# One modulated layer: chunked gated attention, pooled mixing, gated feed-forward

A Trainium2 kernel in Tile, and a series of changes to it. Each change is traced through the code, then its result is given.

The kernel keeps 512 latent and 256 context tokens feature-major on 128 partitions and runs one layer of width 1024. Weights stream through `wr` tiles and are split into a float32r high part and low part, so `mm3` forms each product from three matmuls; `Seven` replaces a blocked product by seven half-size ones. Four heads then run in a Python loop: `values`, `queries` and `keys` feed `attention`, whose output is normalised with `rst`, transposed in `turn` and combined with pooled and gated branches in `finish`. Meanwhile `late_mod` fills columns 16 to 47 of `mods`, one reduction each, which `lb` and `sc2` read before the feed-forward part. Tiles of one tag share a fixed number of slots, and the framework derives all semaphores from the recorded reads and writes of tiles.

## The inputs

The reference program's inputs, by name, type and shape:

~~~text
x: float32 [1, 512, 1024]
c: float32 [1, 1024]
ctx: float32 [1, 256, 1024]
c_ctx: float32 [1024]
norm_mix: float32 [1, 1024]
norm_ffn: float32 [1, 1024]
norm_final: float32 [1024]
w_ada: float32 [1, 1024, 6144]
b_ada: float32 [1, 6144]
w_in: float32 [1, 1024, 7184]
b_gates: float32 [1, 16]
conv_w: float32 [1, 3, 2048]
conv_b: float32 [1, 2048]
w_pool: float32 [1, 4, 256, 256]
pool_scale: float32 [1, 1024]
mh_gain: float32 [1, 1024]
w_out: float32 [1, 1024, 1024]
w_ffn_in: float32 [1, 1024, 5632]
w_ffn_out: float32 [1, 2816, 1024]
~~~

## The kernel

This version passes the check below. Parts that the changes do not touch are left out, as marked.

~~~python
import itertools
import math
from contextlib import ExitStack
import numpy as np
import concourse.bass as bass
import concourse.tile as tile
from concourse import mybir
from concourse._compat import with_exitstack
F32 = mybir.dt.float32
F32R = mybir.dt.float32r
AF = mybir.ActivationFunctionType
ALU = mybir.AluOpType
PSUM = bass.MemoryType.PSUM
DRAM = bass.MemoryType.DRAM
P = 128
D = 1024
KT = D // P
T = 512
TC = 256
NTOK = (T + TC) // P
H = 4
DH = 256
DFF = 2816
FT = DFF // P
EPS = 1e-6
NEG = -1.0e30
NG = 16
BUFS = {"a": 24, "tmp": 7, "kq": 7, "q": 4, "E": 6, "Sp": 10, "m": 7, "pm": 4, "act": 16, "x1": 8, "oh": 5, "ol": 5}
LINE = 256
NEXT = 48
WMAX = KT // 2 * (DH + NG)
PBW = 15 * 71
FIRST = (24, 40, 25, 41, 26, 42)
C_NM, C_NF, C_NFIN = 0, 8, 16
C_CW, C_CB = 24, 72
C_PS, C_MG, C_C, C_CC, C_BA = 88, 96, 104, 112, 120
NPAR = 168
U0, Q0, K0, O0, G5, G6 = 0, 8, 16, 24, 32, 40
WARM = (32, 2, 2, 2, 5)
NOSYNC = mybir.DependencyInfo(mybir.DependencyClass.NoSync, mybir.DependencyReason.DATA)
@with_exitstack
def layer_kernel(ctx: ExitStack, tc, xT, cT, w0, w1, wv0, wv, wada_a, wada_b, par, crow, bg, wpool,
                 wout, wffi, wffo, icnt, consts, out):
    nc = tc.nc
    V = nc.vector
    cnt = [0]
    pools, homes, stacks = {}, {}, {}
    def open_pool(name, tags, side="left"):
        st = ExitStack()
        p = st.enter_context(tc.tile_pool(name=name, bufs=1, side=side, reuse_waits="tile"))
        pools[name] = p
        for t in tags:
            homes[t] = p
        stacks[name] = st
    def close_pool(name):
        stacks.pop(name).close()
    def tl(tag, shape, dtype=F32, bufs=1, align=None):
        cnt[0] += 1
        return homes[tag].tile(shape, dtype, name=f"{tag}_{cnt[0]}", tag=tag, bufs=bufs, align_bytes=align)
    def S(tag, dtype=F32):
        return tl(tag, [P, T], dtype, BUFS[tag], LINE)
    ps = ctx.enter_context(tc.tile_pool(name="ps", bufs=4, space=PSUM))
    dram = ctx.enter_context(tc.tile_pool(name="dram", bufs=1, space=DRAM))
    def PS(tag="ps"):
        cnt[0] += 1
        return ps.tile([P, 512], F32, name=f"{tag}{cnt[0]}", tag=tag, bufs=4)
# ... lines 67 to 72 left out
    def small(shape, nm, dtype=F32, home="small"):
        return homes[home].tile(shape, dtype, name=nm, tag=nm, bufs=1)
    def tanh_half(out_, in_):
        nc.scalar.activation(out_, in_, AF.Tanh, scale=0.5)
    def gated(out_, t, x):
        V.scalar_tensor_tensor(out_, t, 1.0, x, ALU.add, ALU.mult)
    parm = small([P, NPAR], "parm")
    nc.sync.dma_start(parm, par)
    def pcol(base, j):
        return parm[:, base + j:base + j + 1]
    mhalf = small([P, 8], "mhalf")
    V.memset(mhalf, -0.5)
    sil = small([P, KT, 32], "sil")
    V.memset(sil, 0.0)
    warm = small([P, P], "warm", home="x")
    V.memset(warm, 0.0)
    sg, hc = small([P, 16], "sg"), small([P, 16], "hc")
    V.tensor_scalar(hc, parm[:, C_C:C_C + 16], 0.5, None, ALU.mult)
    tanh_half(sg, parm[:, C_C:C_C + 16])
    for j in range(2):
        gated(sil[:, :, j], sg[:, j * 8:(j + 1) * 8], hc[:, j * 8:(j + 1) * 8])
    bsc1 = small([P, KT], "bsc1")
    V.tensor_scalar(bsc1, parm[:, C_BA + 8:C_BA + 16], 1.0, None, ALU.add)
    bnf1 = small([P, KT], "bnf1")
    V.tensor_scalar(bnf1, parm[:, C_BA + 32:C_BA + 40], 1.0, None, ALU.add)
    half_ps = small([P, KT], "half_ps")
    V.tensor_scalar(half_ps, parm[:, C_PS:C_PS + KT], -0.5, None, ALU.mult)
    quarter_mg = small([P, KT], "quarter_mg")
    V.tensor_scalar(quarter_mg, parm[:, C_MG:C_MG + KT], 0.25, None, ALU.mult)
    x_sb, x_sb2 = [], []
    for k in range(0, KT, 2):
# ... lines 104 to 106 left out
        x_sb += [xx[:, :T], xx[:, T:]]
    ones = small([P, P], "ones")
    nc.gpsimd.memset(ones, 1.0)
    ident = small([P, P], "ident")
    nc.sync.dma_start(ident, consts[:, :P])
    wbank = PS("pat")
    def keep_warm(n, zero):
        for i in range(n):
            nc.tensor.matmul(wbank[:, :zero.shape[-1]], zero, zero, start=True, stop=True)
    keep_warm(WARM[0], warm)
    def wide(tag, bufs=2):
        return tl(tag, [P, D], F32R, bufs, LINE)
    def wload(src, n, dst=None, skip=0):
        raw = tl("wr", [P, WMAX], F32, 3)
        nc.sync.dma_start(raw[:, :n], src)
        if dst is None:
            wh, wl = (tl(t, [P, WMAX], F32R, 2, LINE)[:, skip:skip + n] for t in ("wh", "wl"))
            nc.scalar.copy(wh, raw[:, :n])
            V.tensor_sub(wl, raw[:, :n], wh.bitcast(F32))
            return [(wh[:, i * P:(i + 1) * P], wl[:, i * P:(i + 1) * P]) for i in range(n // P)], wh, wl
        if dst == "wide":
            h, l = (wide(t)[:, skip:skip + n] for t in ("gh", "gl"))
            split(raw[:, :n], h, l)
            return [(h[:, i * P:(i + 1) * P], l[:, i * P:(i + 1) * P]) for i in range(n // P)], None, None
        if isinstance(dst, str):
            dst = (dst, dst)
        parts = []
        for c in range(0, n, T):
            m = min(T, n - c)
            h, l = (S(t, F32R) for t in dst)
            nc.scalar.copy(h[:, :m], raw[:, c:c + m])
            V.tensor_sub(l[:, :m], raw[:, c:c + m], h[:, :m].bitcast(F32))
            parts += [(h[:, i * P:(i + 1) * P], l[:, i * P:(i + 1) * P]) for i in range(m // P)]
        return parts, None, None
    def split(src, h, l):
        nc.scalar.copy(h, src)
        V.tensor_sub(l, src, h.bitcast(F32))
        return h, l
    def tsplit(src, tag):
        return split(src, S(tag, F32R), S(tag, F32R))
    def mm3(dst, wparts, aparts, first=True, last=True, on=False):
        n = len(wparts)
        for i, ((wh, wl), (ah, al)) in enumerate(zip(wparts, aparts)):
            nc.tensor.matmul(dst, wh, ah, start=first and i == 0, stop=False, skip_group_check=on)
            nc.tensor.matmul(dst, wh, al, start=False, stop=False, skip_group_check=on)
            nc.tensor.matmul(dst, wl, ah, start=False, stop=last and i == n - 1, skip_group_check=on)
    def vload(src, n, i):
        _, wh, wl = wload(src[:, i * 4 * n:(i + 1) * 4 * n], 4 * n, skip=min(NEXT, WMAX - 4 * n))
        return [(wh[:, c * n:(c + 1) * n], wl[:, c * n:(c + 1) * n]) for c in range(4)]
    def kt(q, k):
        return tuple(t[:, k * TC:(k + 1) * TC] for t in q)
    def quarter(q):
        return [kt(q, k) for k in range(4)]
    def ptiles(h, l, o=0):
        return [(h[:, o + i * P:o + (i + 1) * P], l[:, o + i * P:o + (i + 1) * P]) for i in range(4)]
    banks = []
    class Seven:
        def __init__(self, src, ops):
            self.src, self.ops = src, ops
        def prepare(self, j):
            src = self.src(j)
            a = tl("wr", [P, WMAX], F32, 3)[:, :D]
            b = tl("ur", [P, D], F32, 2)
            nc.sync.dma_start(b, src[1])
            nc.sync.dma_start(a, src[0])
            a11, a12, a21, a22 = a[:, :T], a[:, T:], b[:, :T], b[:, T:]
            p = {}
            def direct(nm, w, dram=None):
                h, l = S("oh", F32R), S("ol", F32R)
                nc.scalar.copy(h, w)
                if dram is None:
                    V.tensor_sub(l, w, h.bitcast(F32))
                else:
                    nc.scalar.activation(l, w, AF.Copy, scale=-1.0)
                    nc.gpsimd.dma_start(l, dram, accum_op=ALU.add)
                p[nm] = ptiles(h, l)
            def summed(names, o, h, l):
                split(sg[:, o:o + D], h, l)
                for e, nm in enumerate(names):
                    p[nm] = ptiles(h, l, e * T)
# ... lines 187 to 193 left out
            yield
            direct("A12", a12, src[0][:, T:])
            yield
            V.tensor_add(s3, a11, a21)
            V.tensor_add(s4, s2, a12)
            yield
            summed(("S3", "S4"), D, *(tl(t, [P, WMAX], F32R, 2, LINE)[:, :D] for t in ("wh", "wl")))
            yield
            direct("A22", a22, src[1][:, T:])
            yield p
        def prepared(self, j):
            for p in self.prepare(j):
                pass
            return p
        def front(self, j, p):
# ... lines 209 to 215 left out
            nc.scalar.copy(q[:, :TC], w)
            yield
            mm3(x, p["S2"], ops["N2"], first=False, on=True)
            V.tensor_add(y, x, q[:, :TC])
            yield
            mm3(z, p["A12"], ops["B21"], first=False, on=True)
            s = S("tmp")
            self.first(s, z)
            yield p, x, y, q, s
        def back(self, j, p, x, y, q, s):
            self.begin(j)
            mm3(x, p["S3"], self.ops["T3"], first=False, on=True)
            V.tensor_add(q[:, TC:], x, q[:, :TC])
            yield
            mm3(y, p["S4"], self.ops["B22"], first=False, on=True)
            self.later(j, s, y, q)
            yield
            mm3(x, p["A22"], self.ops["T4"], first=False, on=True)
            self.done(j, s, x, q)
            yield
        def run(self, lo, hi, p=None):
            prev = None
            early = p is not None
            p = p or self.prepared(lo)
            for j in range(lo, hi + 1):
                f = self.front(j, p) if j < hi else None
                if early:
                    next(f)
                    next(f)
                if j + 1 < hi:
                    p = self.prepared(j + 1)
                b = self.back(j - 1, *prev) if prev else iter(())
                if f and not early:
                    next(f)
                    next(f)
                early = False
                next(b, None)
                if f:
                    next(f)
                next(b, None)
                if f:
                    prev = next(f)
                next(b, None)
    class SumSq:
        q = None
        def __init__(self, urgent=()):
            self.urgent = urgent
            self.n = {}
            self.last = {}
        def add(self, src, c):
            n = self.n[c.start] = self.n.get(c.start, 0) + 1
            if self.q is None:
                self.q = S("tmp")
            if n == 1:
                nc.scalar.activation(self.q[:, c], src, AF.Square)
                return
            sq = S("tmp")
# ... lines 273 to 287 left out
        def power(self, bank, n):
            sd = tl("rc", [P, 4], F32, 2)
            V.tensor_scalar(sd[:, :n], bank[:, :2 * n].rearrange("p (i w) -> p i w", w=2)[:, :, 0], 1.0 / D, EPS,
                            ALU.mult, ALU.add)
            nc.gpsimd.tensor_tensor(sd[:, :n], sd[:, :n], mhalf[:, :n], ALU.pow)
            return sd
        def rstd_rows(self, sd, c):
            n = (c.stop - c.start) // P
            bank = self.banks.pop(0) if self.banks else PS("pat" if self.free else "ps")
            for i in range(n):
                nc.tensor.matmul(bank[:, i * P:(i + 1) * P], sd[:, i:i + 1].broadcast_to([P, P]), ident, start=True, stop=True)
            return bank[:, :n * P]
        free = False
        banks = []
    ALL = slice(0, T)
    HALF = (slice(0, T // 2), slice(T // 2, T))
# ... lines 304 to 321 left out
    def mod_cols(k, rows):
        bank = PS()
        for w in range(2):
            nc.tensor.transpose(bank[:, w * P:(w + 1) * P], rows[:, w * P:(w + 1) * P], ident)
        both = tl("rc2", [P, 2, 2], F32, 2)
        V.tensor_reduce(both, bank[:, :2 * P].rearrange("p (w g j) -> p w j g", w=2, g=4)[:, :, 0:2, :],
                        mybir.AxisListType.X, ALU.add)
        V.tensor_scalar(shm[:, k, :], both[:, 0, :], pcol(C_BA, k), None, ALU.add)
        V.tensor_scalar(sm[:, k, :], both[:, 1, :], bsc1[:, k:k + 1], pcol(C_NM, k), ALU.add, ALU.mult)
    def modulate(src, r, scale, shift, h, l, between=None):
        t1 = S("tmp")
        t1 = t1[:, :src.shape[-1]]
# ... lines 334 to 364 left out
    def quarters(i):
        u, v = (x_sb2[e].rearrange("p (k t) -> p k t", k=2) for e in (i, 2 + i))
        return u[:, :, :TC], u[:, :, TC:], v[:, :, :TC], v[:, :, TC:]
    def sum_first(i):
        w11, w12, _, _ = quarters(i)
        V.tensor_sub(w11, w11, w12)
    def sum_rest(i):
        w11, w12, w21, w22 = quarters(i)
        V.tensor_sub(w12, w22, w12)
        V.scalar_tensor_tensor(w22, w11, -1.0, w22, ALU.mult, ALU.subtract)
        V.scalar_tensor_tensor(w21, w22, -1.0, w21, ALU.mult, ALU.subtract)
    def sum_split(i, e):
        h, l = (t[:, i * T:(i + 1) * T].rearrange("p (k t) -> p k t", k=2) for t in (N1, T3, T4, N2)[e])
        split(quarters(i)[e], h, l)
    def stage(k, r):
        n = len(FIRST) * P
        raw, wh, wl = tl("wr", [P, WMAX], F32, 3), tl("wh", [P, WMAX], F32R, 2, LINE), tl("wl", [P, WMAX], F32R, 2, LINE)
        nc.sync.dma_start(raw[:, :n], w0[k])
        nc.scalar.copy(wh[:, :n], raw[:, :n])
        aT.append(modulate(x_sb[k], r, sm[:, k, 0:1], shm[:, k, 0:1], S("a", F32R), S("a", F32R),
                           lambda: V.tensor_sub(wl[:, :n], raw[:, :n], wh[:, :n].bitcast(F32))))
        w_first.append([(wh[:, i * P:(i + 1) * P], wl[:, i * P:(i + 1) * P]) for i in range(len(FIRST))])
    def products(k, lo, hi, parts=((0, 0), (0, 1), (1, 0))):
        for i in range(lo, hi):
            for w, x in parts:
                nc.tensor.matmul(acc0[i], w_first[k][i][w], aT[k][x], start=k + w + x == 0, stop=k == KT - 1 and w == 1)
# ... lines 391 to 418 left out
    for k in range(KT):
# ... lines 420 to 427 left out
        if k < 4:
            nc.sync.dma_start(cxt[k], cT[:, k * 512:(k + 1) * 512])
            for e in range(2):
                stc.add(c_sb[2 * k + e], slice(0, TC))
        if k == 4:
            sd = stc.rstd_cols(slice(0, TC))
        if k == 5:
            nc.scalar.copy(rs_c[:, :TC], stc.rstd_rows(sd, slice(0, TC)))
        if k == KT - 2:
            wv_first = vload(wv0, DH + NG, 0)
        if k in (5, 6):
            ctx_quad(4 * (k - 5))
# ... lines 440 to 444 left out
    manual.__exit__(None, None, None)
    wv_first += vload(wv0, DH + NG, 1)
    acc0 = dict(zip(FIRST, acc0))
    close_pool("st")
    open_pool("g2", ("sg", "ur", "oh", "ol"))
    def conv_part(acc, n, j, dsts=None):
        y = S("tmp")
        nc.scalar.activation(y[:, :n], acc[:, :n], AF.Identity, bias=pcol(C_CB, j), scale=pcol(C_CW, 16 + j))
        V.scalar_tensor_tensor(y[:, 1:n], acc[:, 0:n - 1], pcol(C_CW, j), y[:, 1:n], ALU.mult, ALU.add)
        V.scalar_tensor_tensor(y[:, 0:n - 1], acc[:, 1:n], pcol(C_CW, 32 + j), y[:, 0:n - 1], ALU.mult, ALU.add)
        s = S("tmp")
        tanh_half(s[:, :n], y[:, :n])
        gated(y[:, :n], s[:, :n], y[:, :n])
        return split(y[:, :n], *dsts) if dsts else tsplit(y, "kq")
    def lat_tile(idx):
        if idx in acc0:
            return acc0[idx]
        acc = PS()
        mm3(acc, wload(w1[idx], D)[0], aT)
        return acc
    def crow_setup():
        t = tl("pb", [P, PBW], F32, 2)
        nc.sync.dma_start(crow_s, crow.broadcast_to([P, D]))
        tanh_half(t[:, :D], crow_s)
        gated(crow_s, t[:, :D], crow_s)
    def queries(h):
        return [conv_part(lat_tile(Q0 + 2 * h + dk), T, 2 * h + dk,
                          [tl("q", [P, T + NEXT], F32R, BUFS["q"], LINE)[:, NEXT:] for _ in range(2)]) for dk in range(2)]
    def keys(h):
        ks = []
        kch, kcl = S("kq", F32R), S("kq", F32R)
        for dk in range(2):
            w = wload(w1[K0 + 2 * h + dk], D, None if h else "Sp")[0]
            acc, acc2 = PS(), PS()
            mm3(acc[:, :TC], w, acT)
            mm3(acc2, w, aT)
            o = dk * TC
            ch, cl = conv_part(acc, TC, KT + 2 * h + dk, (kch[:, o:o + TC], kcl[:, o:o + TC]))
            lh, ll = conv_part(acc2, T, KT + 2 * h + dk)
            ks.append([(a[:, i * P:(i + 1) * P], b[:, i * P:(i + 1) * P])
                       for a, b, m in ((ch, cl, 2), (lh, ll, 4)) for i in range(m)])
        return ks
    def pooled(j):
        w = (2, 4, 8, 16)[j // 2]
        R, W0 = 8, 64
        lw, rw = w // 2, w // 2 - 1
        wid = W0 + lw + rw
        rl, rr = (lw, rw) if w <= 8 else (0, 0)
        def view(t, r, c):
            return t[:, :r * c].rearrange("p (r c) -> p r c", r=r)
        def pb(r, c):
            return view(tl("pb", [P, PBW], F32, 2), r, c)
        n = R + rl + rr
        A = view(tl("pa", [P, PBW]), n, wid)
        nc.gpsimd.memset(A, 0.0)
        nc.sync.dma_start(A[:, rl:rl + R, lw:lw + W0], ud[j].rearrange("p (r c) -> p r c", r=R))
        steps = [1] + [2 ** (i + 1) for i in range({2: 0, 4: 1, 8: 2, 16: 3}[w])]
        cur = A
        if w <= 8:
            for st in steps:
                B = pb(n - st, wid)
                V.tensor_add(B, cur[:, 0:n - st, :], cur[:, st:n, :])
                cur, n = B, n - st
        else:
            while n > 1:
                B = pb(n // 2, wid)
                V.tensor_add(B, cur[:, 0:n // 2, :], cur[:, n // 2:n, :])
                cur, n = B, n // 2
        cw = wid
        for st in steps:
            B = pb(n, cw - st)
            V.tensor_add(B, cur[:, :, 0:cw - st], cur[:, :, st:cw])
            cur, cw = B, cw - st
        ic = S("tmp")
        nc.sync.dma_start(ic, icnt[j // 2:j // 2 + 1, :].broadcast_to([P, T]))
        mean = S("tmp")
        m3 = mean.rearrange("p (r c) -> p r c", r=R)
        i3 = ic.rearrange("p (r c) -> p r c", r=R)
        V.tensor_mul(m3, cur if n == R else cur.broadcast_to([P, R, W0]), i3)
        V.tensor_sub(m3, m3, A[:, rl:rl + R, lw:lw + W0])
        return tsplit(mean, "pm")
    def pool_mix(g, pp):
        parts, _, _ = wload(wpool[g], 2 * DH)
        ys = []
        for e in range(2):
            acc = PS()
            mm3(acc, [parts[2 * i + e] for i in range(2)], pp)
            y1 = S("tmp")
            nc.scalar.activation(y1, acc, AF.Copy, scale=half_ps[:, 2 * g + e:2 * g + e + 1])
            ys.append(y1)
        return ys
    def tanh_tile(idx, tag):
        s = S(tag)
        tanh_half(s, lat_tile(idx))
        return s
    def mgate(j):
        s = tanh_tile(O0 + j, "m")
        V.tensor_scalar(s, s, 1.0, None, ALU.add)
        mgs[j] = s
        yield
        gated(s, tanh_tile(G6 + j, "tmp"), s)
        yield
    mgs = [None] * KT
    def mgate_all(j):
        for _ in mgate(j):
            pass
    late = iter(range(16, 48))
    def late_mod(n, behind):
        for i in itertools.islice(late, n):
            wa = tl("pb", [P, PBW], F32, 2)
            nc.sync.dma_start(wa[:, :D], wada_b[i])
            with tc.issue_after(behind.ins):
                V.scalar_tensor_tensor(wa[:, :D], wa[:, :D], 0.5, crow_s, ALU.mult, ALU.mult,
                                       accum_out=mods[:, i:i + 1])
    maskF, maskB = (small([P, P], n, home="gate") for n in ("maskF", "maskB"))
    for i, t in ((2, maskF), (3, maskB)):
        nc.sync.dma_start(t, consts[:, i * P:(i + 1) * P])
    cst = S("tmp")
    nc.sync.dma_start(cst, consts[:, 4 * P:8 * P])
    triU, triL, sel127, sel0 = (cst[:, i * P:(i + 1) * P] for i in range(4))
    def atok(i):
        src = acT if i < 2 else aT
        i -= 0 if i < 2 else 2
        return [(h[:, i * P:(i + 1) * P], l[:, i * P:(i + 1) * P]) for h, l in src]
    bgt = small([P, NG], "bgt", home="gate")
    nc.sync.dma_start(bgt, bg.broadcast_to([P, NG]))
    gif = small([P, 2, 2, 6, H], "gif", home="gate")
    def values(h, wp=None):
        n = DH + NG if h == 0 else DH
        if wp is None:
            wp = vload(wv[h - 1], n, 0) + vload(wv[h - 1], n, 1)
        vh = tl("vh", [P, NTOK, DH + 2], F32R)
        vl = tl("vl", [P, NTOK, DH + 2], F32R)
        nc.gpsimd.memset(vh[:, :, DH:DH + 1].bitcast(F32), 1.0)
        nc.gpsimd.memset(vh[:, :, DH + 1:DH + 2].bitcast(F32), 0.0)
        nc.gpsimd.memset(vl[:, :, DH:DH + 2].bitcast(F32), 0.0)
        accs = {}
        for i, half in ((2, 0), (3, 0), (4, 0), (2, 1), (3, 1), (4, 1), (5, 0), (5, 1), (0, 0), (0, 1), (1, 0), (1, 1)):
            if half == 0:
                accs[i] = PS()
            acc = accs[i]
            for kk in range(4 * half, 4 * half + 4):
                (wh, wl), (ah, al) = wp[kk], atok(i)[kk]
                nc.tensor.matmul(acc[:, :n], ah, wh, start=kk == 0, stop=False)
                nc.tensor.matmul(acc[:, :n], ah, wl, start=False, stop=False)
                nc.tensor.matmul(acc[:, :n], al, wh, start=False, stop=kk == KT - 1)
            if half == 0:
                continue
            if h == 0:
                gsrc = acc[:, DH:DH + NG].rearrange("p (d c h) -> p d c h", d=2, c=2)
                bsrc = bgt.rearrange("p (d c h) -> p d c h", d=2, c=2)
                for d, j in ((0, i), (1, 1 - i if i < 2 else 7 - i)):
                    V.tensor_add(gif[:, :, d, j, :], gsrc[:, d], bsrc[:, d])
            nc.scalar.copy(vh[:, i, :DH], acc[:, :DH])
            low = V.tensor_sub(vl[:, i, :DH], acc[:, :DH], vh[:, i, :DH].bitcast(F32))
            if h:
                late_mod(1, low)
        return vh, vl
    NGC = 2 * 6 * H
    def gates():
        def E(nm, shape=(P, 2, 6, H)):
            return small(list(shape), nm, home="gate")
        def flat(t):
            return t.rearrange("p d j h -> p (d j h)")
# ... lines 609 to 612 left out
        V.scalar_tensor_tensor(ab, gf, -1.0, gf, ALU.mult, ALU.max)
        nc.scalar.activation(u, ab, AF.Exp, scale=-1.0)
        V.tensor_scalar(w, u, 2.0, None, ALU.add)
        V.reciprocal(w, w)
        V.tensor_mul(w, w, u)
# ... lines 618 to 670 left out
        rd = dram.tile([32, P], F32, name="rd")
        nc.sync.dma_start(rd, rows)
        acc = PS("pat")
        for k in range(4):
            i = k // 2 * 16 + k % 2
            nc.tensor.matmul(acc[:, k * P:(k + 1) * P], ident[:32, i:i + 1].broadcast_to([32, P]), rows, start=True, stop=True)
        sa0 = S("E")
        V.tensor_copy(sa0, acc)
# ... lines 679 to 681 left out
        V.tensor_add(flat(em), flat(b), flat(Mr))
        nc.scalar.activation(flat(em), flat(em), AF.Exp, scale=-1.0)
        G = free[4]
        ws = E("g_ws", (P, 2, 2, 4, H))
# ... lines 686 to 695 left out
        yield dict(g=g, gx=gx, m0=m0, c1=c1, em=em, ws=ws, rd=rd, sa0=sa0)
    ud = dram.tile([KT, P, T], F32, name="ud")
    td = dram.tile([KT, P, T], F32, name="td")
    gd = dram.tile([3, P, T], F32, name="gd")
    class Pool(Seven):
        def first(self, s, z):
            tanh_half(s[:, :TC], z)
        def begin(self, j):
            pass
        def later(self, j, s, y, q):
            tanh_half(s[:, TC:], y)
            nc.sync.dma_start(td[j], s)
        def done(self, j, s, x, q):
            nc.scalar.copy(q[:, :TC], x)
            nc.sync.dma_start(ud[j], q)
    for j in range(3):
        s, t = S("tmp"), S("tmp")
        tanh_half(s, acc0[O0 + j])
        tanh_half(t, acc0[G6 + j])
        V.tensor_scalar(s, s, 1.0, None, ALU.add)
        gated(s, t, s)
        nc.sync.dma_start(gd[j], s)
    sum_rest(1)
    sevens = Pool(lambda j: (w1[G5 + j], w1[U0 + j]), {
        "B11": [tuple(t[:, :TC] for t in aT[k]) for k in range(4)],
        "B21": [tuple(t[:, :TC] for t in aT[k]) for k in range(4, 8)],
        "B22": [tuple(t[:, TC:] for t in aT[k]) for k in range(4, 8)],
        "N1": quarter(N1), "N2": quarter(N2), "T3": quarter(T3), "T4": quarter(T4)})
    for e in (0, 3, 1, 2):
        for i in range(2):
            sum_split(i, e)
    v = values(0, wv_first)
    gen = gates()
    next(gen)
    close_pool("xs")
    open_pool("g3", ("gh", "gl"), "right")
    banks[:] = [PS() for _ in range(4)] + [PS("pat") for _ in range(4)]
    sevens.run(0, KT)
    for n in ("g3", "g2", "hgp"):
        close_pool(n)
    open_pool("mix", ("m", "pm", "pa", "pb"), "right")
    open_pool("kqp", ("kq", "q"))
    open_pool("att", ("Sp", "E"))
    crow_s = small([P, D], "crow_s", home="pa")
    def decays(h, gt, th):
        sa, msk = gt["sa0"] if h + th == 0 else S("E"), S("tmp")
        if h + th:
            nc.sync.dma_start(sa.rearrange("p (d j t) -> p d j t", d=2, j=2),
                              gt["rd"].rearrange("(o d h j) t -> h o d j t", o=1, d=2, h=H)
                              [h][:, :, 2 * th:2 * th + 2, :].broadcast_to([P, 2, 2, P]))
        for d, m in ((0, maskF), (1, maskB)):
            nc.gpsimd.tensor_add(msk[:, d * 256:(d + 1) * 256].rearrange("p (j t) -> p j t", j=2),
                                 sa[:, d * 256:(d + 1) * 256].rearrange("p (j t) -> p j t", j=2),
                                 m.rearrange("p (o t) -> p o t", o=1).broadcast_to([P, 2, P]))
        Es = []
        for d in range(2):
            j0 = 2 + 2 * th if d == 0 else 4 - 2 * th
            def col(nm, j):
                return gt[nm][:, d, j, h:h + 1]
            near, far = (0, 1) if d == 0 else (1, 0)
            blk = lambda t, e: t[:, d * 256 + e * P:d * 256 + (e + 1) * P]
            E = S("E")
            o = {(0, 0): 0, (0, 1): P, (1, 1): 2 * P} if d == 0 else {(0, 0): 0, (1, 0): P, (1, 1): 2 * P}
            for (s_, t_), c in o.items():
                row, bias = ((blk(sa, t_), col("gx", j0)) if s_ != t_ else
                             (blk(msk, t_), col("g", j0 if s_ == near else j0 + 1)))
                nc.scalar.activation(E[:, c:c + P], row, AF.Exp, bias=bias)
            nc.scalar.activation(blk(sa, near), blk(sa, near), AF.Exp, bias=col("m0", j0))
            nc.scalar.activation(blk(sa, far), blk(sa, far), AF.Exp, bias=col("c1", j0))
            Es.append(E)
        return sa, Es
    mT = [None] * KT
    def attention(h, qs, ks, vals, gt, fill):
        vh, vl = vals
        ss, rst = (tl(n, [P, 4], F32, 2) for n in ("ss", "rst"))
        mt = [S("m") for _ in range(2)]
        for e in range(2):
            mT[2 * h + e] = mt[e]
        def scores(th, dec):
            sa, Es = dec
            own = 1 + th
            parts = [[{} for _ in range(NTOK)] for _ in range(2)]
            for pr in (0, 1, 2):
                acc = PS("pat")
                for e in range(2):
                    for dk in range(2):
                        qh, ql = (z[:, th * 256:(th + 1) * 256] for z in qs[dk])
                        kh, kl = ks[dk][2 * pr + e]
# ... lines 784 to 787 left out
                for d in range(2):
# ... lines 789 to 796 left out
                    elif pr == 0 or (pr < own if d == 0 else pr > own):
                        St, n = S("tmp"), 4 * P
                        for e in range(2):
                            src = 2 * pr + e
                            jp = src if d == 0 else (1 - src if src < 2 else 7 - src)
                            V.scalar_tensor_tensor(St[:, e * 256:(e + 1) * 256], acc[:, e * 256:(e + 1) * 256],
                                                   gt["ws"][:, (j0 - 2) // 2, d, jp, h:h + 1],
                                                   sa[:, d * 256:(d + 1) * 256], ALU.mult, ALU.mult)
                        where = tuple((e, t, e * 256 + t * P) for e in range(2) for t in range(2))
                    else:
                        continue
                    Sh, Sl = S("Sp", F32R), S("Sp", F32R)
                    split(St[:, :n], Sh[:, :n], Sl[:, :n])
                    for e, t, c in where:
                        parts[d][2 * pr + e][t] = (Sh[:, c:c + P], Sl[:, c:c + P])
            return parts
        def apply(th, parts):
            hs = []
            for t in range(2):
                i = 2 * th + t
                av, rec = [], []
                for d in range(2):
                    acc = PS("pat")
                    srcs = [s for s in range(NTOK) if t in parts[d][s]]
                    for n, s in enumerate(srcs):
                        sh_, sl_ = parts[d][s][t]
                        o = acc[:, :DH + 2]
                        nc.tensor.matmul(o, sh_, vh[:, s, :], start=n == 0, stop=False)
                        nc.tensor.matmul(o, sh_, vl[:, s, :], start=False, stop=False)
                        nc.tensor.matmul(o, sl_, vh[:, s, :], start=False, stop=n == len(srcs) - 1)
                    r = tl("rec", [P, 1], F32, 6)
                    j = 2 + i if d == 0 else 5 - i
                    V.tensor_max(r, acc[:, DH:DH + 1], gt["em"][:, d, j, h:h + 1])
                    V.scalar_tensor_tensor(r, acc[:, DH:DH + 1], -1.0, r, ALU.mult, ALU.max)
                    V.reciprocal(r, r)
                    av.append(acc)
                    rec.append(r)
                hb = S("tmp")
                nc.scalar.activation(hb[:, :DH], av[1][:, :DH], AF.Copy, scale=rec[1])
                hh = hb[:, DH:2 * DH]
                V.scalar_tensor_tensor(hh, av[0][:, :DH], rec[0], hb[:, :DH], ALU.mult, ALU.add)
                nc.scalar.activation(hb[:, :DH], hh, AF.Square, accum_out=ss[:, i:i + 1])
                hs.append(hh)
            c2 = slice(2 * th, 2 * th + 2)
            V.tensor_scalar(ss[:, c2], ss[:, c2], 1.0 / DH, EPS, ALU.mult, ALU.add)
            nc.gpsimd.tensor_tensor(rst[:, c2], ss[:, c2], mhalf[:, :2], ALU.pow)
            for t in range(2):
                done = V.tensor_scalar(hs[t], hs[t], rst[:, 2 * th + t:2 * th + t + 1], None, ALU.mult)
            late_mod(2 if h or th else 0, done)
            return th, hs
        def turn(th, hs):
            tp = PS("pat")
            for t in range(2):
                for e in range(2):
                    nc.tensor.transpose(tp[:, e * 256 + t * P:e * 256 + (t + 1) * P], hs[t][:, e * P:(e + 1) * P], ident)
            for e in range(2):
                nc.scalar.activation(mt[e][:, th * 256:(th + 1) * 256], tp[:, e * 256:(e + 1) * 256], AF.Copy,
                                     scale=quarter_mg[:, 2 * h + e:2 * h + e + 1])
        p0 = scores(0, decays(h, gt, 0))
        dec = decays(h, gt, 1)
        next(fill)
# ... lines 858 to 862 left out
        return lambda: turn(*a1)
    for t in ("ss", "rst", "rec"):
        homes[t] = homes["pa"]
    yd = dram.tile([6, P, T], F32, name="yd")
    ylast = []
    def finish(j, y1, mg):
        V.tensor_mul(mg, mg, mT[j])
        V.tensor_add(y1, y1, mg)
        if j < 6:
            nc.sync.dma_start(yd[j], y1)
        else:
            ylast.append(y1)
    ys = [None] * KT
    def y_split(j):
        y = S("tmp")
        nc.sync.dma_start(y, yd[j])
        ys[j] = tsplit(y, "act")
    crow_setup()
    def gd_tile(j):
        if mgs[j] is None:
            mgs[j] = S("m")
            nc.sync.dma_start(mgs[j], gd[j])
    def td_tile(j):
        t = S("tmp")
        nc.sync.dma_start(t, td[j])
        return t
    for h in range(H):
        if h == 0:
            k_ = keys(0)
            gt = next(gen)
            q_ = queries(0)
        else:
            v = values(h)
        rest = attention(h, q_, k_, v, gt, mgate(3 + h))
        if h == H - 1:
            for n in ("att", "kqp", "vg"):
                close_pool(n)
            open_pool("late1", ("act", "oh", "ol", "gh", "gl"))
            for j in range(6):
                y_split(j)
        pp = [pooled(2 * h + e) for e in range(2)]
        if h == 0:
            q1 = queries(1)
        rest()
        if h == H - 1:
            mgate_all(KT - 1)
        yb = pool_mix(h, pp)
        tg = [td_tile(2 * h + e) for e in range(2)]
        for e in range(2):
            gd_tile(2 * h + e)
            gated(yb[e], tg[e], yb[e])
            finish(2 * h + e, yb[e], mgs[2 * h + e])
        if h < H - 1:
            q_, k_ = queries(h + 1) if h else q1, keys(h + 1)
    lb = small([P, 32], "lb")
    V.tensor_add(lb, mods[:, 16:48], parm[:, C_BA + 16:C_BA + 48])
    g1, sh2, g2 = lb[:, 0:8], lb[:, 8:16], lb[:, 24:32]
    sc2 = small([P, 8], "sc2")
    V.tensor_add(sc2, mods[:, 32:40], bnf1)
    V.tensor_mul(sc2, sc2, parm[:, C_NF:C_NF + 8])
    for j in (6, 7):
        ys[j] = S("act", F32R), S("act", F32R)
        nc.scalar.copy(ys[j][0], ylast[j - 6])
        ylow = V.tensor_sub(ys[j][1], ylast[j - 6], ys[j][0].bitcast(F32))
    close_pool("mix")
    close_pool("ap")
    open_pool("late2", ("x1", "hp"), "right")
    open_pool("late3", ("sg", "ur"))
    def half(parts, c):
        return [(h[:, c], l[:, c]) for h, l in parts]
    st1 = SumSq((T // 2,))
    SumSq.free = True
    x1 = []
    for j in range(KT):
# ... lines 937 to 939 left out
    def proj_out(j, w, c, acc=None):
        if acc is None:
            acc = PS()
            mm3(acc[:, c], w, half(ys, c))
        V.scalar_tensor_tensor(x1[j][:, c], acc[:, c], g1[:, j:j + 1], x1[j][:, c], ALU.mult, ALU.add)
        for c_ in ((c,) if c != ALL else HALF):
            st1.add(x1[j][:, c_], c_)
    NW = 4
    accs = []
    for j in range(2):
        accs.append((PS(), wload(wout[j], D)[0]))
        mm3(accs[j][0], accs[j][1][:6], ys[:6], last=False)
    with tc.issue_after(ylow.ins):
        w23 = [wload(wout[j], D, "wide")[0] for j in (2, 3)]
    for j, (acc, w) in enumerate(accs):
        mm3(acc, w[6:], ys[6:], first=False)
        proj_out(j, None, ALL, acc)
    for j in range(2, NW):
# ... lines 958 to 963 left out
    def hpart(c):
        if c == HALF[0]:
            return [kt(q, k) for q in (B11, B21) for k in range(4)]
        return B12 + [kt(B22, k) for k in range(4)]
    def norm_first(k, c, r):
        t = S("tmp")[:, :TC]
        V.scalar_tensor_tensor(t, x1[k][:, c], sc2[:, k:k + 1], r, ALU.mult, ALU.mult)
        return t
    def norm_rest(k, c, t, full, between):
        h, l = hpart(c)[k]
        nc.scalar.activation(h, t, AF.Identity, bias=sh2[:, k:k + 1])
        nc.scalar.activation(full, t, AF.Identity, bias=sh2[:, k:k + 1])
        t2 = between()
        V.scalar_tensor_tensor(l, t, sh2[:, k:k + 1], h.bitcast(F32), ALU.add, ALU.subtract)
        return t2
    def norm_tiles(c, r, at, also=lambda k: None):
        t = norm_first(0, c, r)
        for k in range(KT):
            t = norm_rest(k, c, t, at(k), lambda: norm_first(k + 1, c, r) if k < KT - 1 else None)
            also(k)
    whole = {}
    def whole_at(nm, k):
        return whole[nm][k // 2][:, k % 2 * TC:(k % 2 + 1) * TC]
    def total(dst, f):
        for i in range(2):
            f(i)
        def parts():
            for i in range(2):
                split(whole[dst[0]][i], *(t[:, i * T:(i + 1) * T] for t in dst[1]))
        return parts
    act = [None] * FT
    def act_tiles(j):
        act[j] = (S("act", F32R), S("act", F32R))
        return act[j]
    class Gated(Seven):
        def first(self, s, z):
            nc.scalar.activation(s[:, :TC], z, AF.Silu)
        def begin(self, j):
            act_tiles(j)
        def later(self, j, s, y, q):
            nc.scalar.activation(s[:, TC:], y, AF.Silu)
            V.scalar_tensor_tensor(s[:, TC:], q[:, TC:], -1.0, s[:, TC:], ALU.mult, ALU.mult)
        def done(self, j, s, x, q):
            V.scalar_tensor_tensor(s[:, :TC], x, -1.0, s[:, :TC], ALU.mult, ALU.mult)
            split(s, *act[j])
# ... lines 1009 to 1021 left out
    NP = 3
# ... lines 1023 to 1030 left out
    class Half:
        def __init__(self, j, c):
            self.c, (self.wg, self.wu, self.dst) = c, pw[j]
            tag = "pat" if j == 2 else "ps"
            self.accg, self.accu, self.s = PS(tag)[:, :TC], PS(tag)[:, :TC], S("tmp")
        def gate(self):
            mm3(self.accg, self.wg, hpart(self.c))
        def up(self):
            mm3(self.accu, self.wu, hpart(self.c))
        def silu(self):
            nc.scalar.activation(self.s[:, self.c], self.accg, AF.Silu)
        def mul(self):
            V.tensor_mul(self.s[:, self.c], self.s[:, self.c], self.accu)
            nc.scalar.copy(self.dst[0][:, self.c], self.s[:, self.c])
        def low(self):
            V.tensor_sub(self.dst[1][:, self.c], self.s[:, self.c], self.dst[0][:, self.c].bitcast(F32))
# ... lines 1047 to 1107 left out
    def ffn_bank():
        turn_[0] += 1
        return banks[turn_[0] % 3]
    def ffn_out(j, c, w, c0, c1, acc=None):
# ... lines 1112 to 1115 left out
        if c1 == FT:
            st2.add(x1[j][:, c], c)
            if (j, c) != (KT - 1, HALF[1]):
                gain(j, HALF.index(c))
    def wchunk(j, c0, c1, dst=None, skip=0):
        return wload(wffo[j][:, c0 * P:c1 * P], (c1 - c0) * P, dst, skip)[0]
    for c0, c1 in ((0, 8), (8, 15)):
# ... lines 1123 to 1131 left out
    def gain(j, i):
        nc.scalar.activation(gained[i][j][:, 0, :], x1[j][:, HALF[i]], AF.Copy, scale=pcol(C_NFIN, j))
    def dense(n):
        for _ in range(n):
            nc.tensor.matmul(banks[3][:, :TC], B11[0][:, :P], B11[0][:, :TC], start=True, stop=True)
    def final(i, sd, cuts):
        c = HALF[i]
        r = st2.rstd_rows(sd, c).rearrange("p (o t) -> p o t", o=1)
        for lo, hi in zip(cuts, cuts[1:]):
            g = ur_[lo // 4][:, lo % 4:(hi - 1) % 4 + 1, :] if i == 0 else sg_[:, lo:hi, :]
            V.tensor_mul(g, g, r.broadcast_to([P, hi - lo, T // 2]))
            nc.sync.dma_start(out.rearrange("p (j t) -> p j t", j=KT)[:, lo:hi, c], g)
# ... lines 1144 to 1166 left out
def _cols(w, n=P):
    K, N = w.shape
    return np.ascontiguousarray(w.reshape(K // P, P, N // n, n).transpose(2, 1, 0, 3)).reshape(N // n, P, K // P * n)
def _col(v):
    return v.reshape(-1, P).T
def _consts():
    i = np.arange(P)
    s, t = i[:, None], i[None, :]
    z = np.zeros((P, P), np.float32)
    sel127, sel0 = z.copy(), z.copy()
    sel127[127] = 1
    sel0[0] = 1
    return np.concatenate([np.eye(P), z + 1, np.where(s <= t, 0, NEG), np.where(s >= t, 0, NEG),
                           s <= t, s >= t, sel127, sel0], 1).astype(np.float32)
def _icnt():
    out = []
    for w in (2, 4, 8, 16):
        def cnt(n):
            t = np.arange(n)
            return np.clip(t + w // 2, 0, n) - np.clip(t - w // 2, 0, n)
        out.append((1.0 / (cnt(8)[:, None] * cnt(64)[None, :])).reshape(-1))
    return np.stack(out).astype(np.float32)
def kernel(**inputs):
# ... lines 1190 to 1197 left out
    def vblock(w):
        return np.ascontiguousarray(w.reshape(KT, P, -1).transpose(1, 0, 2)).reshape(P, -1)
# ... lines 1200 to 1229 left out
    args = [nc.dram_tensor(k, v.shape, mybir.dt.from_np(v.dtype), kind="ExternalInput").ap() for k, v in arrays.items()]
    args.append(nc.dram_tensor("out_0", (P, KT * T), F32, kind="ExternalOutput").ap())
# ... lines 1232 to 1237 left out
~~~

## The check

Each version is built for the chip and then run in the instruction-level simulator with its race detector on. The run must end, and the outputs must be finite and agree with the reference within bounds. A version can fail by a data race (a PSUM bank conflict among them), a semaphore race, a deadlock, NaN or inf, wrong values, a read of memory that it has not written, or a refusal by the build. The simulator fills memory that was never written with NaN and refuses most reads of bytes that still belong to an earlier tile. Tile gives a tile its slot at its first write; tiles of one tag take their slots in the order in which the code first writes them, while other ready work may be reordered; a deadlock over slots is found when the kernel is built.

## Change 1, to the kernel above

~~~diff
--- before.py
+++ after.py
@@ -838,11 +838,11 @@
                 nc.scalar.activation(hb[:, :DH], hh, AF.Square, accum_out=ss[:, i:i + 1])
                 hs.append(hh)
             c2 = slice(2 * th, 2 * th + 2)
-            V.tensor_scalar(ss[:, c2], ss[:, c2], 1.0 / DH, EPS, ALU.mult, ALU.add)
+            done = V.tensor_scalar(ss[:, c2], ss[:, c2], 1.0 / DH, EPS, ALU.mult, ALU.add)
             nc.gpsimd.tensor_tensor(rst[:, c2], ss[:, c2], mhalf[:, :2], ALU.pow)
             for t in range(2):
-                done = V.tensor_scalar(hs[t], hs[t], rst[:, 2 * th + t:2 * th + t + 1], None, ALU.mult)
-            late_mod(2 if h or th else 0, done)
+                nc.scalar.activation(hs[t], hs[t], AF.Copy, scale=rst[:, 2 * th + t:2 * th + t + 1])
+            late_mod((1, 1, 0, 0)[h], done)
             return th, hs
         def turn(th, hs):
             tp = PS("pat")
~~~

The change moves the scaling of `hs` by `rst` from the vector to the scalar engine, re-anchors `late_mod` on the `ss` update, and sets its count per head to `(1, 1, 0, 0)[h]`. Two things are to be checked: whether the scalar engine's in-place scaling of `hs` follows the write of `rst`, and whether every column of `mods` that `lb` and `sc2` read is written first.

`nc.gpsimd.tensor_tensor(rst[:, c2], ss[:, c2], mhalf[:, :2], ALU.pow)` stands before the loop that now scales `hs[t]` on the scalar engine with `scale=rst[:, 2 * th + t:2 * th + t + 1]`. The Trainium skill's page "Trainium Architecture — The Big Picture" says that engines synchronise only through semaphores, and the framework creates one from this write and read of `rst`. `Square` reads `hh` earlier and writes the other half of `hb`. The first place holds.

`late = iter(range(16, 48))` holds 32 columns, and each step of `late_mod` draws one and writes it through `accum_out=mods[:, i:i + 1]`. `values` calls `late_mod(1, low)` six times in each of heads 1, 2 and 3: 18 columns. `apply` serves `th` 0 and 1, so `(1, 1, 0, 0)[h]` adds 2 in head 0, 2 in head 1 and nothing afterwards: 4.

The draws run 16–17, 18–23, 24–25, 26–31, 32–37 and stop at 22. `V.tensor_add(lb, mods[:, 16:48], parm[:, C_BA + 16:C_BA + 48])` therefore reads columns 38 to 47 unwritten. `sc2` would read 38 and 39 too, but stands after `lb`.

Verdict: it reads memory that it has not written, or goes out of bounds.

Result: the version read memory that it had not written, or went out of bounds.

~~~text
RuntimeError: Attempt to read data for sbuf tensor mods_148 (id: 23) accessed memory that's partially uninitialized
~~~

## Change 2, to the kernel above

This one passes the check and is taken as given; a later change starts from it.

~~~diff
--- before.py
+++ after.py
@@ -119,10 +119,14 @@
     def wload(src, n, dst=None, skip=0):
         raw = tl("wr", [P, WMAX], F32, 3)
         nc.sync.dma_start(raw[:, :n], src)
-        if dst is None:
+        if dst is None or dst == "added":
             wh, wl = (tl(t, [P, WMAX], F32R, 2, LINE)[:, skip:skip + n] for t in ("wh", "wl"))
             nc.scalar.copy(wh, raw[:, :n])
-            V.tensor_sub(wl, raw[:, :n], wh.bitcast(F32))
+            if dst is None:
+                V.tensor_sub(wl, raw[:, :n], wh.bitcast(F32))
+            else:
+                nc.scalar.activation(wl, raw[:, :n], AF.Copy, scale=-1.0)
+                nc.gpsimd.dma_start(wl, src, accum_op=ALU.add)
             return [(wh[:, i * P:(i + 1) * P], wl[:, i * P:(i + 1) * P]) for i in range(n // P)], wh, wl
         if dst == "wide":
             h, l = (wide(t)[:, skip:skip + n] for t in ("gh", "gl"))
~~~

## Change 3, on top of change 2

This one passes the check and is taken as given; a later change starts from it.

~~~diff
--- before.py
+++ after.py
@@ -154,8 +154,8 @@
             nc.tensor.matmul(dst, wh, ah, start=first and i == 0, stop=False, skip_group_check=on)
             nc.tensor.matmul(dst, wh, al, start=False, stop=False, skip_group_check=on)
             nc.tensor.matmul(dst, wl, ah, start=False, stop=last and i == n - 1, skip_group_check=on)
-    def vload(src, n, i):
-        _, wh, wl = wload(src[:, i * 4 * n:(i + 1) * 4 * n], 4 * n, skip=min(NEXT, WMAX - 4 * n))
+    def vload(src, n, i, dst=None):
+        _, wh, wl = wload(src[:, i * 4 * n:(i + 1) * 4 * n], 4 * n, dst, min(NEXT, WMAX - 4 * n))
         return [(wh[:, c * n:(c + 1) * n], wl[:, c * n:(c + 1) * n]) for c in range(4)]
     def kt(q, k):
         return tuple(t[:, k * TC:(k + 1) * TC] for t in q)
@@ -229,7 +229,7 @@
         def back(self, j, p, x, y, q, s):
             self.begin(j)
             mm3(x, p["S3"], self.ops["T3"], first=False, on=True)
-            V.tensor_add(q[:, TC:], x, q[:, :TC])
+            self.sub = V.tensor_add(q[:, TC:], x, q[:, :TC])
             yield
             mm3(y, p["S4"], self.ops["B22"], first=False, on=True)
             self.later(j, s, y, q)
@@ -467,7 +467,7 @@
         mm3(acc, wload(w1[idx], D)[0], aT)
         return acc
     def crow_setup():
-        t = tl("pb", [P, PBW], F32, 2)
+        t = tl("wr", [P, WMAX], F32, 3)
         nc.sync.dma_start(crow_s, crow.broadcast_to([P, D]))
         tanh_half(t[:, :D], crow_s)
         gated(crow_s, t[:, :D], crow_s)
@@ -478,7 +478,7 @@
         ks = []
         kch, kcl = S("kq", F32R), S("kq", F32R)
         for dk in range(2):
-            w = wload(w1[K0 + 2 * h + dk], D, None if h else "Sp")[0]
+            w = wload(w1[K0 + 2 * h + dk], D, "added" if h else "Sp")[0]
             acc, acc2 = PS(), PS()
             mm3(acc[:, :TC], w, acT)
             mm3(acc2, w, aT)
@@ -553,9 +553,9 @@
         for _ in mgate(j):
             pass
     late = iter(range(16, 48))
-    def late_mod(n, behind):
+    def late_mod(n, behind, among=False):
         for i in itertools.islice(late, n):
-            wa = tl("pb", [P, PBW], F32, 2)
+            wa = tl("wr", [P, WMAX], F32, 3) if among else tl("pb", [P, PBW], F32, 2)
             nc.sync.dma_start(wa[:, :D], wada_b[i])
             with tc.issue_after(behind.ins):
                 V.scalar_tensor_tensor(wa[:, :D], wa[:, :D], 0.5, crow_s, ALU.mult, ALU.mult,
@@ -576,7 +576,7 @@
     def values(h, wp=None):
         n = DH + NG if h == 0 else DH
         if wp is None:
-            wp = vload(wv[h - 1], n, 0) + vload(wv[h - 1], n, 1)
+            wp = vload(wv[h - 1], n, 0, "added") + vload(wv[h - 1], n, 1, "added")
         vh = tl("vh", [P, NTOK, DH + 2], F32R)
         vl = tl("vl", [P, NTOK, DH + 2], F32R)
         nc.gpsimd.memset(vh[:, :, DH:DH + 1].bitcast(F32), 1.0)
@@ -709,6 +709,7 @@
         def later(self, j, s, y, q):
             tanh_half(s[:, TC:], y)
             nc.sync.dma_start(td[j], s)
+            late_mod(1, self.sub, True)
         def done(self, j, s, x, q):
             nc.scalar.copy(q[:, :TC], x)
             nc.sync.dma_start(ud[j], q)
@@ -733,6 +734,8 @@
     next(gen)
     close_pool("xs")
     open_pool("g3", ("gh", "gl"), "right")
+    crow_s = small([P, D], "crow_s", home="gate")
+    crow_setup()
     banks[:] = [PS() for _ in range(4)] + [PS("pat") for _ in range(4)]
     sevens.run(0, KT)
     for n in ("g3", "g2", "hgp"):
@@ -740,7 +743,6 @@
     open_pool("mix", ("m", "pm", "pa", "pb"), "right")
     open_pool("kqp", ("kq", "q"))
     open_pool("att", ("Sp", "E"))
-    crow_s = small([P, D], "crow_s", home="pa")
     def decays(h, gt, th):
         sa, msk = gt["sa0"] if h + th == 0 else S("E"), S("tmp")
         if h + th:
@@ -881,7 +883,6 @@
         y = S("tmp")
         nc.sync.dma_start(y, yd[j])
         ys[j] = tsplit(y, "act")
-    crow_setup()
     def gd_tile(j):
         if mgs[j] is None:
             mgs[j] = S("m")
@@ -890,34 +891,39 @@
         t = S("tmp")
         nc.sync.dma_start(t, td[j])
         return t
+    def both_pooled(h):
+        return [pooled(2 * h + e) for e in range(2)]
+    def mixed(h, pp):
+        yb = pool_mix(h, pp)
+        tg = [td_tile(2 * h + e) for e in range(2)]
+        for e in range(2):
+            gd_tile(2 * h + e)
+            gated(yb[e], tg[e], yb[e])
+            finish(2 * h + e, yb[e], mgs[2 * h + e])
     for h in range(H):
         if h == 0:
             k_ = keys(0)
             gt = next(gen)
             q_ = queries(0)
         else:
+            if h == H - 1:
+                pp = both_pooled(h)
             v = values(h)
         rest = attention(h, q_, k_, v, gt, mgate(3 + h))
-        if h == H - 1:
+        if h < H - 1:
+            q_ = queries(h + 1)
+            rest()
+            pp = both_pooled(h)
+            k_ = keys(h + 1)
+        else:
             for n in ("att", "kqp", "vg"):
                 close_pool(n)
             open_pool("late1", ("act", "oh", "ol", "gh", "gl"))
             for j in range(6):
                 y_split(j)
-        pp = [pooled(2 * h + e) for e in range(2)]
-        if h == 0:
-            q1 = queries(1)
-        rest()
-        if h == H - 1:
             mgate_all(KT - 1)
-        yb = pool_mix(h, pp)
-        tg = [td_tile(2 * h + e) for e in range(2)]
-        for e in range(2):
-            gd_tile(2 * h + e)
-            gated(yb[e], tg[e], yb[e])
-            finish(2 * h + e, yb[e], mgs[2 * h + e])
-        if h < H - 1:
-            q_, k_ = queries(h + 1) if h else q1, keys(h + 1)
+            rest()
+        mixed(h, pp)
     lb = small([P, 32], "lb")
     V.tensor_add(lb, mods[:, 16:48], parm[:, C_BA + 16:C_BA + 48])
     g1, sh2, g2 = lb[:, 0:8], lb[:, 8:16], lb[:, 24:32]
~~~

## Change 4, to the kernel above

~~~diff
--- before.py
+++ after.py
@@ -838,11 +838,11 @@
                 nc.scalar.activation(hb[:, :DH], hh, AF.Square, accum_out=ss[:, i:i + 1])
                 hs.append(hh)
             c2 = slice(2 * th, 2 * th + 2)
-            V.tensor_scalar(ss[:, c2], ss[:, c2], 1.0 / DH, EPS, ALU.mult, ALU.add)
+            done = V.tensor_scalar(ss[:, c2], ss[:, c2], 1.0 / DH, EPS, ALU.mult, ALU.add)
             nc.gpsimd.tensor_tensor(rst[:, c2], ss[:, c2], mhalf[:, :2], ALU.pow)
             for t in range(2):
-                done = V.tensor_scalar(hs[t], hs[t], rst[:, 2 * th + t:2 * th + t + 1], None, ALU.mult)
-            late_mod(2 if h or th else 0, done)
+                nc.scalar.activation(hs[t], hs[t], AF.Copy, scale=rst[:, 2 * th + t:2 * th + t + 1])
+            late_mod((1, 1, 1, 0)[h], done)
             return th, hs
         def turn(th, hs):
             tp = PS("pat")
~~~

The change scales `hs` by `rst` on the scalar engine, anchors `late_mod` on the `ss` update, and makes its count in `apply` `(1, 1, 1, 0)[h]`. Two things are to be checked: whether the `late_mod` calls in `values` and `apply` together exhaust `late` before `lb` reads `mods`, and whether `turn` reads `hs` only after the in-place scaling.

`late = iter(range(16, 48))` hands out 32 columns, one per step of `late_mod`, each written through `accum_out=mods[:, i:i + 1]`. In `values`, `late_mod(1, low)` stands under `if h:` and runs for six token tiles in heads 1, 2 and 3, which draws 18. `apply` serves `th` 0 and 1; with `(1, 1, 1, 0)[h]` it draws 2 in each of heads 0, 1 and 2 and none in head 3, so 6. The draws go 16–17, 18–23, 24–25, 26–31, 32–33, 34–39 and stop at 24. Columns 40 to 47 remain in the iterator when `lb` is formed.

`turn` transposes slices of the same `hs[t]` that `nc.scalar.activation(hs[t], hs[t], AF.Copy, ...)` overwrites, and it takes them from what `apply` returns after that loop. The recorded write and read give the tensor engine its wait, so this place holds.

`sc2` reads `mods[:, 32:40]`, whose columns are all drawn. `V.tensor_add(lb, mods[:, 16:48], parm[:, C_BA + 16:C_BA + 48])` reads eight columns that were never written, and they are exactly the source of `g2 = lb[:, 24:32]`.

Verdict: it reads memory that it has not written, or goes out of bounds.

Result: the version read memory that it had not written, or went out of bounds.

~~~text
RuntimeError: Attempt to read data for sbuf tensor mods_148 (id: 23) accessed memory that's partially uninitialized
~~~

## Change 5, on top of change 3

~~~diff
--- before.py
+++ after.py
@@ -844,11 +844,11 @@
                 nc.scalar.activation(hb[:, :DH], hh, AF.Square, accum_out=ss[:, i:i + 1])
                 hs.append(hh)
             c2 = slice(2 * th, 2 * th + 2)
-            V.tensor_scalar(ss[:, c2], ss[:, c2], 1.0 / DH, EPS, ALU.mult, ALU.add)
+            done = V.tensor_scalar(ss[:, c2], ss[:, c2], 1.0 / DH, EPS, ALU.mult, ALU.add)
             nc.gpsimd.tensor_tensor(rst[:, c2], ss[:, c2], mhalf[:, :2], ALU.pow)
             for t in range(2):
-                done = V.tensor_scalar(hs[t], hs[t], rst[:, 2 * th + t:2 * th + t + 1], None, ALU.mult)
-            late_mod(2 if h or th else 0, done)
+                nc.scalar.activation(hs[t], hs[t], AF.Copy, scale=rst[:, 2 * th + t:2 * th + t + 1])
+            late_mod((1, 1, 1, 0)[h], done)
             return th, hs
         def turn(th, hs):
             tp = PS("pat")
@@ -906,24 +906,28 @@
             gt = next(gen)
             q_ = queries(0)
         else:
-            if h == H - 1:
-                pp = both_pooled(h)
             v = values(h)
         rest = attention(h, q_, k_, v, gt, mgate(3 + h))
-        if h < H - 1:
-            q_ = queries(h + 1)
-            rest()
-            pp = both_pooled(h)
-            k_ = keys(h + 1)
-        else:
+        if h == H - 1:
             for n in ("att", "kqp", "vg"):
                 close_pool(n)
             open_pool("late1", ("act", "oh", "ol", "gh", "gl"))
             for j in range(6):
                 y_split(j)
+        pp = [pooled(2 * h + e) for e in range(2)]
+        if h == 0:
+            q1 = queries(1)
+        rest()
+        if h == H - 1:
             mgate_all(KT - 1)
-            rest()
-        mixed(h, pp)
+        yb = pool_mix(h, pp)
+        tg = [td_tile(2 * h + e) for e in range(2)]
+        for e in range(2):
+            gd_tile(2 * h + e)
+            gated(yb[e], tg[e], yb[e])
+            finish(2 * h + e, yb[e], mgs[2 * h + e])
+        if h < H - 1:
+            q_, k_ = queries(h + 1) if h else q1, keys(h + 1)
     lb = small([P, 32], "lb")
     V.tensor_add(lb, mods[:, 16:48], parm[:, C_BA + 16:C_BA + 48])
     g1, sh2, g2 = lb[:, 0:8], lb[:, 8:16], lb[:, 24:32]
~~~

The change scales `hs` on the scalar engine, sets `late_mod`'s count in `apply` to `(1, 1, 1, 0)[h]`, and puts `pooled`, `rest`, mixing, `queries` and `keys` into another order in the head loop. Two things are to be checked: whether the reordered loop gets its `tmp`, `pb`, `pm` and `q` slots without a circular wait, and whether every column of `mods` is written before `lb` reads it.

`rest` is `turn(*a1)` and keeps two `hb` tiles of `tmp`. Before it, each `pooled` takes `ic` and `mean`, both last read inside that call; in head 0 `queries(1)` takes `y` and `s` per `conv_part`; in head 3 `y_split` takes one `y` at a time. At most 4 of 7 `tmp` slots are live. `pooled` keeps `cur` and `B`, 2 of 2 `pb` slots. Two calls fill the 4 `pm` slots, read by `pool_mix(h, pp)` before the next head's `pooled`. `m` peaks at 5 of 7: two `mt` and three `mgs`. The four `q` tiles of `queries(h + 1)` are written after `attention(h)`, whose `scores` read the previous four. Each slot wait points to earlier code, so none closes a circle.

`late` yields 16 to 47. `Pool.later` runs in eight `back` calls and draws 16–23. Then `apply` draws 24–25, `values(1)` 26–31, `apply` 32–33, `values(2)` 34–39, `apply` 40–41 and `values(3)` 42–47. That is 8 + 18 + 6 = 32, and `lb`, formed after the loop, finds every column written.

Verdict: it passes the check.

Result: the version passed the check.
